# A change to a kernel

A Trainium2 kernel in raw Bass. Each change is traced through the code before it is run; then its result is given, and at the end why.

## The inputs

From the reference program:

~~~python
D_MODEL = 1024
BATCH = 1
SEQ = 256
DEPTH = 2
HEAD_DIM = 64
N_HEADS = 4
BRANCH_WIDTH = N_HEADS * HEAD_DIM
N_BRANCHES = 4
Q_BLOCK = 128
RMS_EPS = 1e-6
DSW_PATTERNS = ((128, 1), (512, 4), (2048, 16))
MLA_Q_RANK = 192
MLA_KV_RANK = 128
MLA_NOPE_DIM = 64
MLA_ROPE_DIM = 32
MLA_V_DIM = 64
ROPE_THETA = 10000.0
NSA_CMP_BLOCK = 32
NSA_CMP_STRIDE = 16
NSA_CMP_HIDDEN = 128
NSA_SEL_BLOCK = 64
NSA_TOP_N = 16
NSA_WINDOW = 512
NSA_KV_DIM = 64
NSA_FORCE_SCORE = 1e9
N_ALIBI_HEADS = 8
D_IN = sum(w for _, w in IN_SPLITS)
N_MIXERS = 2
N_ATTN_LAYERS = (DEPTH + 1) // 2
N_RWKV_LAYERS = DEPTH // 2
DA_HEADS = 8
DA_HEAD_DIM = D_MODEL // (2 * DA_HEADS)
DA_QBLOCK = 128
RMS_EPS_2 = 1e-5
RW_HEAD = 64
RW_HEADS = D_MODEL // RW_HEAD
RW_DECAY_LORA = max(32, int(round(1.8 * D_MODEL ** 0.5 / 32)) * 32)
RW_AAA_LORA = max(32, int(round(1.8 * D_MODEL ** 0.5 / 32)) * 32)
RW_MV_LORA = max(32, int(round(1.3 * D_MODEL ** 0.5 / 32)) * 32)
RW_GN_EPS = 64e-5
MOE_GROUPS = 4
def setup_inputs(seed=0):
    out = dict(first_inputs(seed))
    for name, value in second_inputs(seed + 1).items():
        if name != "x":
            out[name + "_2"] = value
    return out
def setup_inputs(seed=0):
    import zlib
    import numpy as np
    out = dict(_drawn_inputs(seed))
    spreads = {}
    factors = {'mla_q_norm': 7.563,
     'mla_kv_norm': 4.418,
     'nsa_b1': 8.0,
     'nsa_b2': 6.786,
     'b_merge': 8.0,
     'attn_subln_g_2': 6.259,
     'rw_w1_2': 8.0,
     'rw_w2_2': 8.0,
     'rw_a0_2': 5.66,
     'rw_k_k_2': 8.0,
     'rw_k_a_2': 7.034,
     'rw_lnx_g_2': 22.492,
     'rw_lnx_b_2': 24.318,
     'moe_rg_b_2': 8.0,
     'moe_re_b_2': 8.0}
    for name, (base, spread) in spreads.items():
        noise = np.random.default_rng([zlib.crc32(name.encode()), seed]).standard_normal(out[name].shape)
        drawn = base * np.exp(spread * noise) if base else spread * noise
        out[name] = __import__('jax').numpy.asarray(drawn.astype(out[name].dtype))
    for name, factor in factors.items():
        out[name] = (out[name] * factor).astype(out[name].dtype)
    return out
~~~

## The kernel

This version passes the check below. Parts that the changes do not touch are left out, as marked.

~~~python
import math
from contextlib import ExitStack
import numpy as np
import concourse.bass as bass
from concourse import mybir
F = mybir.dt.float32
ALU = mybir.AluOpType
ACT = mybir.ActivationFunctionType
AX = mybir.AxisListType.X
ADD, SUB, MUL, MAX, MIN = ALU.add, ALU.subtract, ALU.mult, ALU.max, ALU.min
P = 128
S = 256
D = 1024
NT = 2
KT = 8
# ... lines 16 to 24 left out
def tables():
    s = 2.0 ** -(np.arange(8) + 1.0)
    sl_a, sl_c = s[0::2], s[1::2]
    t = np.arange(S)
# ... lines 29 to 36 left out
        for tt in range(NT):
# ... lines 38 to 40 left out
    per_tile("bc", np.stack([np.where(dist >= 0, -sl_c[h] * dist, NEG) for h in HORD]))
    per_tile("cz", np.stack([causal] * 4))
    dc = t[:, None] - (np.arange(15) * 16 + 31)[None, :]
    cmp_b = np.full((NT, P, 4, 32), NEG)
    for u, h in enumerate(HORD):
        b = np.where(dc >= 0, -sl_c[h] * dc, NEG)
        cmp_b[:, :, u, :15] = b.reshape(NT, P, 15)
    for tt in range(NT):
        out[f"cm{tt}"] = cmp_b[tt].reshape(P, 128)
    strict = (t[:, None] < t[None, :]).astype(np.float64)
    out["st0"] = strict[:P, :]
    out["st1"] = strict[P:, P:]
    inv = 10000.0 ** (-np.arange(16) / 16.0)
    ang = (t[:, None] * inv[None, :]).reshape(NT, P, 16)
    for name, f in (("cos", np.cos), ("sin", np.sin)):
        v = f(ang).transpose(1, 0, 2)
        v = np.repeat(v[:, :, None, :], 4, axis=2).reshape(P, 8, 16)
        out[name] = np.concatenate([v, v], axis=1).reshape(P, 256)
    out["idn"] = np.eye(P)
# ... lines 60 to 66 stand in the diff
    out["mle"] = (a <= b).astype(float)
    out["m16"] = ((a < b) & (a // 16 == b // 16)).astype(float)
    out["n16"] = ((a > b) & (a // 16 == b // 16)).astype(float)
    out["m32"] = ((a < b) & (a // 16 != b // 16) & (a // 32 == b // 32)).astype(float)
    out["n32"] = ((a > b) & (a // 16 != b // 16) & (a // 32 == b // 32)).astype(float)
    out["m64"] = ((a < b) & (a // 32 != b // 32)).astype(float)
    out["n64"] = ((a > b) & (a // 32 != b // 32)).astype(float)
    out["mgt"] = (a > b).astype(float)
    out["i64"] = (a == b).astype(float)
    out["iog"] = np.tile(np.arange(4.0), (P, 1))
    out["ios"] = np.tile(np.arange(64.0), (P, 1))
    out["ioe"] = np.tile(np.arange(32.0), (P, 1))
    out["rst"] = np.tile((np.arange(S) % 64 != 0).astype(float), (P, 1))
    return {k: np.ascontiguousarray(v, np.float32) for k, v in out.items()}
FIRST_TABLES = ("ba0", "ba1", "bc0", "bc1", "cm0", "cm1", "st0", "cos", "sin", "upp")
class Queue:
    def __init__(self, name, sem, chained):
        self.name, self.sem, self.chained = name, sem, chained
        self.items, self.n, self.first = [], 0, []
    def add(self, fn, waits=(), inc=1, chain=None):
        waits = list(waits) + self.first
        self.first = []
        if (self.chained if chain is None else chain) and self.n:
            waits.append((self.sem, self.n))
        self.items.append((fn, waits, self.sem if inc else None, 1))
        self.n += 1 if inc else 0
        return (self.sem, self.n)
    def dma(self, out, in_, sem, waits=()):
        self.items.append((lambda e: e.dma_start(out, in_), list(waits) + self.first, sem, 16))
        self.first = []
    def last(self):
        return (self.sem, self.n)
    def ago(self, k):
        return (self.sem, self.n - k)
    def wait_for(self, eng, waits, seen):
        for w in waits:
            w = w() if callable(w) else w
            if w is None:
                continue
            s, v = w
            if v > seen.get(id(s), 0) and not (s is self.sem and not self.chained):
                eng.wait_ge(s, v)
                seen[id(s)] = v
    def split(self, flag, waits):
        self.outer, self.n0 = self.items, self.n
# ... lines 112 to 114 left out
    def other(self):
        self.yes, self.n1 = self.items, self.n
        self.items, self.n = [], self.n0
    def join(self):
        assert self.n == self.n1, (self.name, self.n - self.n0, self.n1 - self.n0)
        self.outer.append((self.fl[0], self.fl[1], (self.yes, self.items), None))
        self.items = self.outer
    def emit(self, eng, items=None, seen=None):
        seen = {} if seen is None else seen
        for fn, waits, sem, by in self.items if items is None else items:
            self.wait_for(eng, waits, seen)
            if by is None:
# ... lines 127 to 135 left out
            if sem is not None:
                ins.then_inc(sem, by)
class Chunk:
    def __init__(self, ap, tok):
        self.ap, self.tok, self.free = ap, tok, None
def program(nc, T, out, stop=None, dump=None):
    tabs = tables()
    with ExitStack() as ctx:
# ... lines 144 to 147 left out
        V = Queue("vector", sem("sv"), True)
        A = Queue("scalar", sem("sa"), True)
        G = Queue("gpsimd", sem("sg"), True)
        M = Queue("tensor", sem("sm"), False)
# ... lines 152 to 154 left out
        pfree = [[] for _ in range(4)]
        pnext = [0]
        def ps():
            i = pnext[0] % 4
            pnext[0] += 1
            return i, psum[i]
        def tt(q, o, a, b, op, *w, **k):
            return q.add(lambda e: e.tensor_tensor(o, a, b, op), w, **k)
        def ts(q, o, a, s1, s2, op0, op1, *w, **k):
            if op1 is None:
                return q.add(lambda e: e.tensor_scalar(o, a, s1, None, op0), w, **k)
            return q.add(lambda e: e.tensor_scalar(o, a, s1, s2, op0, op1), w, **k)
        def stt(o, a, s, b, op0, op1, *w, **k):
            return V.add(lambda e: e.scalar_tensor_tensor(out=o, in0=a, scalar=s, in1=b, op0=op0, op1=op1), w, **k)
        def red(o, a, op, *w, **k):
            return V.add(lambda e: e.tensor_reduce(o, a, AX, op), w, **k)
        def rec(o, a, *w, **k):
            return V.add(lambda e: e.reciprocal(o, a), w, **k)
        def cp(q, o, a, *w, **k):
            if q is A:
                return q.add(lambda e: e.activation(o, a, ACT.Copy), w, **k)
            return q.add(lambda e: e.tensor_copy(o, a), w, **k)
        def act(o, a, f, *w, bias=None, scale=1.0, acc=None, **k):
            kw = {"scale": scale}
            if bias is not None:
                kw["bias"] = bias
            if acc is not None:
                kw["accum_out"] = acc
            return A.add(lambda e: e.activation(o, a, f, **kw), w, **k)
        def ms(q, o, v, *w):
            return q.add(lambda e: e.memset(o, v), w)
        def mm(lst, *w):
            tok = None
            for n, (o, l, r, s0, s1) in enumerate(lst):
                end = n == len(lst) - 1
                tok = M.add(lambda e, o=o, l=l, r=r, s0=s0, s1=s1:
                            e.matmul(o, l, r, start=s0, stop=s1, skip_group_check=True),
                            w if n == 0 else (), inc=1 if end else 0)
            return tok
# ... lines 194 to 200 left out
        def barrier():
            toks = [q.last() for q in queues if q.n and q is not W]
            for q in (V, A, G, M):
                q.first += [t for t in toks if t[0] is not q.sem]
# ... lines 205 to 219 left out
        def load(*parts):
# ... lines 221 to 223 left out
            for j, (dst, src) in enumerate(parts):
                waits = []
                if j == 0 and old is not None:
                    waits = old if isinstance(old, list) else [lambda: old.free]
                W.dma(dst(ring[k]), src, rsem[k], waits)
# ... lines 229 to 235 left out
        def load_cols(ap, c0, w):
            c = load((cols(w, ap.shape[0] // P), wsrc(ap, c0, w)))
            c.v = c.ap[:, 0:ap.shape[0] // P * w].rearrange("p (k n) -> p k n", n=w)
            return c
        x = sb("x", 2 * D).rearrange("p (t d) -> p t d", t=NT)
        hb = sb("hb", 2 * D).rearrange("p (t d) -> p t d", t=NT)
        hT = sb("hT", 2 * D).rearrange("p (k s) -> p k s", k=KT)
        mT = sb("mT", 2 * D).rearrange("p (k s) -> p k s", k=KT)
# ... lines 244 to 246 left out
        def carve(w):
            a = arena[:, apos[0]:apos[0] + w]
            apos[0] += w
            assert apos[0] <= 21900, apos[0]
            return a
        s_c, s_f = sem("s_c"), sem("s_f")
        nload = {id(s_c): 0, id(s_f): 0}
        def start_load(dst, src, s=s_f):
            A.dma(dst, src, s)
            nload[id(s)] += 16
        tab = {}
# ... lines 258 to 266 left out
        vec = sb("vec", T["vecs"].shape[1])
        row = sb("row", T["rows"].shape[1])
        rw36 = sb("rw36", 2 * KT * 36).rearrange("p (l k n) -> p l k n", l=2, k=KT)
        lnr = [sb(f"lnr{i}", 2 * D).rearrange("p (a d) -> p a d", a=2) for i in range(1)]
# ... lines 271 to 282 left out
        A.first.append((rsem[1], 16))
# ... lines 284 to 308 left out
        VO, RO = vec_layout(), row_layout()
        def vcol(name, k=0, parts=slice(0, P)):
            o = VO[name] + k
            return vec[parts, o:o + 1]
# ... lines 313 to 346 left out
        def proj_T(lhs, rhs, nk, outs, *w):
            lst = []
            for o, c in outs:
                for k in range(nk):
                    lst.append((o, lhs[:, k, c], rhs[:, k, :], k == 0, k == nk - 1))
            return mm(lst, *w)
        def proj_tok(lhs, rhs, nk, o, c, *w):
            lst = []
            for t in range(NT):
                for k in range(nk):
                    lst.append((o[t], lhs[:, k, t * P:(t + 1) * P], rhs[:, k, c], k == 0, k == nk - 1))
            return mm(lst, *w)
# ... lines 359 to 361 left out
        def two(p, w):
            return p.rearrange("p (a n) -> p a n", a=2)[:, :, 0:w]
# ... lines 364 to 376 left out
        def exps4(t, mx, SL, guard):
            sm = sml(4)
            p4 = Pb[t][:, 0:4 * SL].rearrange("p (u n) -> p u n", u=4)
# ... lines 380 to 388 left out
        def attn4(score, scale, bias, vals, dst, fill, *w):
            got = {}
# ... lines 391 to 395 left out
            for t in (1, 0):
                p4, ri, tok = got[t]
# ... lines 398 to 425 left out
        def first_layer(l):
# ... lines 427 to 432 left out
            kT = carve(512).rearrange("p (j s) -> p j s", j=2)
# ... lines 434 to 460 left out
            def score_qk(q, k, t):
                SL = P * (t + 1)
# ... lines 463 to 467 left out
            def merge_gate(b, half, dst):
                c = load_cols(T["w_merge"][l, b], 512 * half, 512)
                def step(m):
# ... lines 471 to 475 left out
                    for n in range(2):
                        k = 2 * m + n
                        act(dst[:, k * 256:(k + 1) * 256], p[:, n * 256:(n + 1) * 256], ACT.Sigmoid, tok,
                            bias=vcol("bm", 32 * l + 8 * b + 4 * half + k))
# ... lines 480 to 482 left out
            def fill():
                b, half = gates_left.pop(0)
                step = merge_gate(b, half, sgates[b][:, 1024 * half:1024 * half + 1024])
# ... lines 486 to 510 left out
            barrier()
# ... lines 512 to 516 left out
            rT = carve(256).rearrange("p (k s) -> p k s", k=1)
# ... lines 518 to 554 left out
            e2 = cp(A, kT, p[:, 512:1024].rearrange("p (j s) -> p j s", j=2))
# ... lines 556 to 575 left out
            t1 = tmp[:, 0:256].rearrange("p (u n) -> p u n", u=16)
            x1, x2 = qk[:, :, 0:16], qk[:, :, 16:32]
# ... lines 578 to 594 left out
            def score_b(t):
                SL = P * (t + 1)
# ... lines 597 to 608 left out
            barrier()
# ... lines 610 to 621 left out
            blk = carve(480).rearrange("p (q n) -> p q n", q=32)
# ... lines 623 to 688 left out
            got = {}
# ... lines 690 to 697 left out
            for t in (1, 0):
                p4, ri, tok = got[t]
# ... lines 700 to 710 left out
            o4 = ob.rearrange("p t (h n) -> p (t h) n", h=4)
# ... lines 712 to 723 left out
            barrier()
# ... lines 725 to 763 left out
            i2, p2 = ps()
            tok = mm(lst, V.last(), *pfree[i])
            tok2 = mm([(p2[:, 0:512], tab["upp"], sp[1], True, True)], *pfree[i2])
# ... lines 767 to 787 left out
            for b in range(4):
                cb = load_cols(T["w_branch"][l, b], 0, D)
                for half in range(2):
                    i2, p2 = ps()
                    tok2 = proj_T(cb.v, yT[b], 2, [(p2[:, n * 256:(n + 1) * 256], slice((4 * half + n) * P, (4 * half + n + 1) * P))
                                                   for n in range(4)], cb.tok, A.last(), *pfree[i2])
                    cb.free = M.last()
                    if b < 3:
                        sg = sgates[b][:, 1024 * half:1024 * half + 1024]
                    else:
                        sg = sg3[half]
# ... lines 799 to 803 left out
                if b == 0:
                    sg3 = [tmp, Pb[1]]
                    for half in range(2):
                        step = merge_gate(3, half, sg3[half])
# ... lines 808 to 818 left out
            barrier()
# ... lines 820 to 849 left out
        def diff_attention():
            apos[0] = 0
            qT = carve(2048).rearrange("p (h s) -> p h s", h=8)
            kT = carve(2048).rearrange("p (h s) -> p h s", h=8)
# ... lines 854 to 881 left out
            for n in range(2):
                c = load_cols(wq, 2048 + 512 * n, 512)
                i, p = ps()
                o3 = p.rearrange("p (t n) -> p t n", t=NT)
# ... lines 886 to 890 left out
            def score(g, t):
                SL = P * (t + 1)
# ... lines 893 to 898 left out
            def front(g, t):
                SL = P * (t + 1)
                mx = scores4(t, score(g, t), SL, 0.125, tab[f"cz{t}"], False, *toks)
                return exps4(t, mx, SL, False)
            def back(g, t, p4, ri, tok):
                SL = P * (t + 1)
# ... lines 905 to 926 left out
            got = {}
# ... lines 928 to 942 left out
        def out_proj(w, srcT, lni, *wt):
# ... lines 944 to 953 left out
            barrier()
        def route(l, gates, sel):
# ... lines 956 to 992 left out
            e2 = carve(64).rearrange("p (t n) -> p t n", t=NT)
# ... lines 994 to 1007 left out
        def moe(l, lni):
# ... lines 1009 to 1021 left out
            sg = [carve(256).rearrange("p (k n) -> p k n", k=4) for _ in range(2)]
# ... lines 1023 to 1046 left out
            barrier()
            pg, pt = psum[2], psum[3]
            oh4, og4 = (a.rearrange("p (t e n) -> p t e n", t=NT, e=2) for a in (oh, og))
            def places(pr, *w):
                pr = min(pr, E // 2 - 1)
                e2 = slice(2 * pr, 2 * pr + 2)
                tt(V, oh4, bc(pos[:, :, e2].unsqueeze(3), [P, 2, 2, CAP]),
                   bc(tab["ios"].unsqueeze(1).unsqueeze(1), [P, 2, 2, CAP]), ALU.is_equal, *w)
                tt(V, og4, oh4, bc(gates[:, :, e2].unsqueeze(3), [P, 2, 2, CAP]), MUL)
            def gather(pr, buf, buf2, *w):
# ... lines 1057 to 1059 left out
                tok2 = tr([(buf2[:, t * P:(t + 1) * P], og[:, t * P:(t + 1) * P], idn) for t in range(NT)])
# ... lines 1061 to 1063 left out
                cp(A, ogT[pr % 2], buf2[:, 0:256], tok2)
                places(pr + 1, tok2)
            places(0)
            gather(0, psum[0], psum[1], V.last())
            for pr in range(E // 2):
                gu_c, dn_c = [], []
                for a in range(2):
                    wg = T["moe_w_gu_2"][l, 2 * pr + a]
                    gu_c.append([load_cols(wg, 0, 512), load_cols(wg, 512, 512)])
                for a in range(2):
                    dn_c.append(load_cols(T["moe_w_down_2"][l, 2 * pr + a], 0, D))
# ... lines 1075 to 1080 left out
                for a in range(2):
                    c0, c1 = gu_c[a]
                    lst = [(dst[:, n * 256:(n + 1) * 256], c.v[:, k, n * P:(n + 1) * P], hT[:, k, :], k == 0, k == KT - 1)
                           for dst, c in ((pg, c0), (pt, c1)) for n in range(4) for k in range(KT)]
                    tok = mm(lst, c0.tok, c1.tok, v_hid, a_all)
                    act(dsg, pg, ACT.Sigmoid, tok, V.last())
# ... lines 1087 to 1091 left out
                for a in range(2):
                    h3 = hid[a].rearrange("p (k s) -> p k s", k=4)
                    for t in range(NT):
# ... lines 1095 to 1097 left out
                        stt(acc[:, t, :], psum[t], gates[:, t, 2 * pr + a:2 * pr + a + 1], acc[:, t, :], MUL, ADD, tok)
                for _ in range(2):
                    mm([(pg[0:1, 0:1], idn[:, 0:1], idn[:, 0:1], True, True)], V.last())
                for _ in range(4):
                    act(pad[0:1], tab["one"][0:1, 0:1], ACT.Copy)
# ... lines 1103 to 1105 left out
                for a in range(2):
                    c0, c1 = gu_c[a]
                    o = pg[:, 512 * a:512 * a + 512]
                    lst = [(o[64 * m:64 * m + 64, :], xp[:, k, a * CAP:(a + 1) * CAP], c.v[:, k, :], k == 0, k == KT - 1)
                           for k in range(KT) for m, c in enumerate((c0, c1))]
# ... lines 1111 to 1115 left out
                for a in range(2):
                    o = psum[0][:, 512 * a:512 * a + 512]
                    tok = tr([(o[:, k * P:(k + 1) * P], gu[a][:, k * P:(k + 1) * P], idn) for k in range(4)], a_gu, v_all)
                    o4 = o.rearrange("p (k n) -> p k n", k=4)
                    act(sg[a], o4[:, :, 0:64], ACT.Sigmoid, tok)
                    tt(V, sg[a], sg[a], o4[:, :, 0:64], MUL, A.last())
                    tt(V, hs_[a], sg[a], o4[:, :, 64:128], MUL)
                v_hs = V.last()
                for n in range(2):
                    h = slice(n * 512, (n + 1) * 512)
# ... lines 1126 to 1128 left out
                for n in range(2):
                    h = slice(n * 512, (n + 1) * 512)
# ... lines 1131 to 1136 left out
                for a in range(2):
                    for c in gu_c[a]:
                        c.free = (M.sem, m0 + 1 + a)
                    dn_c[a].free = M.last()
            give_back()
            for k in range(4):
                pfree[k] = [V.last(), A.last()]
            dmp(f"moe{l}", acc)
            layer_norm(lambda t: acc[:, t, :], lni)
            barrier()
        def rwkv():
            apos[0] = 0
            def big():
                return carve(2048).rearrange("p (k s) -> p k s", k=KT)
            def flat(a):
                return a.rearrange("p k s -> p (k s)")
            rT, kT, kk, aT, Lc = (big() for _ in range(5))
            vt = carve(2048).rearrange("p (t n) -> p t n", t=NT)
            gt = carve(2048).rearrange("p (t n) -> p t n", t=NT)
            bon = carve(32).rearrange("p (t h) -> p t h", t=NT)
# ... lines 1157 to 1271 stand in the diff
            def half_of(a, c):
                return a.rearrange("p (u c n) -> p c u n", c=2, n=64)[64 * c:64 * c + 64, c]
            def rows_of(a, c):
                return u3(a)[64 * c:64 * c + 64]
# ... lines 1276 to 1295 stand in the diff
            ms(V, stb, 0.0)
            def mask(k, parts=slice(0, P)):
                return bc(tab[k][parts].unsqueeze(1), [parts.stop - parts.start, 16, 64])
            def spread(q, dst, src, t, *w):
                d5 = dst.rearrange("p (k c a n) -> p a k c n", k=KT, c=2, a=2)
                for hh in range(2):
                    h = slice(64 * hh, 64 * hh + 64)
                    tok = cp(q, d5[h, hh], src[h, :, t * P:(t + 1) * P].rearrange("p k (c n) -> p k c n", c=2), *w)
                return tok
            def pair(dst, lhs, rhs, t, m, *w):
                i, p = ps()
                r4 = rhs.rearrange("p (k c n) -> p k c n", k=KT, c=2)
                tok = mm([(p[64 * c:64 * c + 64, k * P:(k + 1) * P], lhs[:, k, t * P + 64 * c:t * P + 64 * c + 64],
                           r4[:, k, c, :], True, True) for k in range(KT) for c in range(2)], *w, *pfree[i])
                pfree[i] = [tt(V, u3(dst), u3(p), mask(m), MUL, tok)]
                return tok
            free = [zero] * 4
            place = (dict(a=0, b=2, r=1), dict(a=3, b=0, r=2))
            for t in range(NT):
                d, pl = B[t], place[t]
                ta = spread(A, bd[pl["a"]], aa, t, free[pl["a"]])
                tb = spread(A, bd[pl["b"]], bT, t, free[pl["b"]])
                t_r = spread(V, bd[pl["r"]], rT, t, free[pl["r"]])
                pair(d["N"], bT, bd[pl["a"]], t, "mlt", ta)
                free[pl["a"]] = pair(d["ak"], kT, bd[pl["a"]], t, "mlt")
                free[pl["b"]] = pair(d["D"], aa, bd[pl["b"]], t, "mgt", tb)
                pair(d["rb"], bT, bd[pl["r"]], t, "mle", t_r)
                free[pl["r"]] = pair(d["rk"], kT, bd[pl["r"]], t, "mle")
            for t in range(NT):
                d = B[t]
                d["nb"], d["db"] = (bd[1], bd[3]) if t == 0 else (bd[0], bd[2])
                fr = (free[1], free[3]) if t == 0 else (free[0], free[2])
                for src, dst, one, m, big_, f in ((d["N"], d["n"], d["Y"], "m16", d["nb"], fr[0]),
                                                  (d["D"], d["d"], d["X"], "n16", d["db"], fr[1])):
                    tok = tt(V, u3(dst), u3(src), mask(m), MUL)
                    for c in range(2):
                        tok2 = cp(A, half_of(big_, c), rows_of(dst, c), tok, f)
# ... lines 1333 to 1386 stand in the diff
                    for c in range(2):
                        h = slice(64 * c, 64 * c + 64)
# ... lines 1389 to 1416 stand in the diff
                for src, dst in ((bT, d["btok"]), (kT, d["ktok"])):
                    i, p = ps()
                    tok = tr([(p[:, k * P:(k + 1) * P], src[:, k, t * P:(t + 1) * P], idn) for k in range(KT)],
                             V.last(), A.last(), *pfree[i])
                    pfree[i] = [cp(A, dst, p, tok)]
            def blk_(a, c, u):
                return a[64 * c:64 * c + 64, u * 64:(u + 1) * 64]
            for t in range(NT):
                d = B[t]
                i, p = ps()
                tok = mm([(blk_(p, c, u), blk_(d["ak"], c, u), blk_(vt[:, t, :], c, u), True, True)
                          for u in range(16) for c in range(2)], V.last(), *pfree[i])
                pfree[i] = [cp(V, d["mv"], p, tok)]
            barrier()
            s3 = stb.rearrange("p (k a n) -> p k a n", k=KT, a=2)
            for t in range(NT):
                d, v_, y = B[t], vt[:, t, :], hb[:, t, :]
                mv, U = d["mv"], d["U"]
                for c in range(2):
                    rows = slice(64 * c, 64 * c + 64)
                    tk = slice(t * P + 64 * c, t * P + 64 * c + 64)
# ... lines 1438 to 1440 left out
                    i2, p2 = ps()
                    tok2 = mm([(p2[rows, k * P:(k + 1) * P], rT[:, k, tk], stb[:, k * P:(k + 1) * P], True, True)
                               for k in range(KT)], *pfree[i2])
                    pfree[i] = [tt(V, mv[rows], mv[rows], p[rows], ADD, tok)]
                    v_mv = V.last()
                    pfree[i2] = [cp(A, y[rows], p2[rows], tok2)]
                    i, p = ps()
                    tok = mm([(blk_(p, c, u), blk_(d["Y"], c, u), blk_(mv, c, u), True, True) for u in range(16)],
                             v_mv, *pfree[i])
                    pfree[i] = [cp(V, U[rows], p[rows], tok)]
                    i2, p2 = ps()
                    lst2 = []
                    for u in range(16):
                        k, hh = u // 2, u % 2
                        o = p2[64 * hh:64 * hh + 64, k * 64:(k + 1) * 64]
                        lst2.append((o, blk_(d["btok"], c, u), blk_(U, c, u), True, False))
                        lst2.append((o, blk_(d["ktok"], c, u), blk_(v_, c, u), False, True))
                    tok2 = mm(lst2, V.last(), *pfree[i2])
                    s2 = st.rearrange("p k n -> p (k n)")
                    tt(V, s2, s2, p2[:, 0:512], ADD, tok2)
                    pfree[i2] = [V.last()]
                    e = tt(V, st, st, bc(pc[:, :, 2 * t + c:2 * t + c + 1], [P, 8, 64]), MUL)
                    cp(A, s3[64:128, :, 1], st[64:128], e)
                    cp(V, s3[0:64, :, 0], st[0:64])
                    i, p = ps()
                    lst = []
                    for u in range(16):
                        lst.append((blk_(p, c, u), blk_(d["rb"], c, u), blk_(U, c, u), True, False))
                        lst.append((blk_(p, c, u), blk_(d["rk"], c, u), blk_(v_, c, u), False, True))
                    tok = mm(lst, *pfree[i])
                    pfree[i] = [tt(V, y[rows], y[rows], p[rows], ADD, tok, A.last())]
            for k in spare_k:
                rwait[k] = [V.last(), A.last(), M.last()]
                order.append(k)
            lnfree[0] = V.last()
            dmp("wkv", hb)
            r, rtok = rows_in(4)
            h16 = hb.rearrange("p t (h n) -> p (t h) n", h=16)
            sq = flat(rT).rearrange("p (u n) -> p u n", u=32)
            mu, va = carve(32), carve(32)
            red(mu, h16, ADD, M.last())
            ts(V, mu, mu, 1.0 / 64, None, MUL, None)
            tt(V, h16, h16, bc(mu.unsqueeze(2), [P, 32, 64]), SUB)
# ... lines 1484 to 1487 left out
            tt(V, hb, hb, bc(r[:, 0:1, :], [P, 2, D]), MUL, rtok)
            lnfree[0] = tt(V, hb, hb, bc(r[:, 1:2, :], [P, 2, D]), ADD)
            tt(V, sq, vt.rearrange("p t (h n) -> p (t h) n", h=16),
               bc(bon.rearrange("p t h -> p (t h)").unsqueeze(2), [P, 32, 64]), MUL)
            tt(V, h16, h16, sq, ADD)
            tt(V, hb, hb, gt, MUL)
            oT = kT
            e = to_T(hb, oT, V.last())
            out_proj(T["rw_w_o_2"][0], oT, 3, *e)
        s_o = sem("s_o")
        if stop is None or stop[0] != "l":
            final_norm()
            dmp("x1", x)
            if stop != "fn":
                diff_attention()
                dmp("xa", x)
                if stop != "da":
# ... lines 1505 to 1507 left out
                    if stop != "m0":
                        rwkv()
                        dmp("xr", x)
# ... lines 1511 to 1513 left out
        A.items.append((lambda e: None, [(s_o, 16)], None, 0))
        for d in dumps:
            A.items.append((lambda e: None, [d], None, 0))
        block = ctx.enter_context(nc.Block())
        @block.sync
        def _(eng):
            W.emit(eng)
        @block.gpsimd
        def _(eng):
            G.emit(eng)
        @block.scalar
        def _(eng):
            A.emit(eng)
        @block.tensor
        def _(eng):
            M.emit(eng)
        @block.vector
        def _(eng):
# ... lines 1532 to 1584 left out
def kernel(**inputs):
# ... lines 1586 to 1589 left out
    T = {k: nc.dram_tensor(f"in_{k}", a.shape, mybir.dt.from_np(a.dtype), kind="ExternalInput").ap() for k, a in arrays.items()}
# ... lines 1591 to 1594 left out
~~~

## The check

Each version is built for the chip and then run in the instruction-level simulator with its race detector on. The run must end, and the outputs must be finite and agree with the reference within bounds. A version can fail by a data race, a semaphore race, a deadlock, NaN or inf, wrong values, a read of memory that it has not written, or a refusal by the build. The simulator fills memory that was never written with NaN and refuses most reads of bytes that still belong to an earlier tile.

## Change 1, to the kernel above

~~~diff
--- before.py
+++ after.py
@@ -60,7 +60,8 @@
     i = np.arange(P)
     out["upp"] = (i[:, None] > i[None, :]).astype(float)
     out["one"] = np.ones((P, P))
-    out["blk"] = (i[:, None] // 64 == i[None, :] // 64).astype(float)
+    out["hnd32"] = (i[:, None] // 64 == np.arange(32)[None, :]).astype(float)
+    out["dnh"] = (i[:, None] % 32 == i[None, :] // 64).astype(float)
     out["hnd"] = (i[:, None] // 64 == np.arange(2)[None, :]).astype(float)
     a, b = i[:, None] % 64, np.arange(64)[None, :]
     out["mlt"] = (a < b).astype(float)
@@ -1157,115 +1158,124 @@
             pc = carve(32).rearrange("p (k c) -> p k c", k=KT)
             st = carve(512).rearrange("p (k n) -> p k n", k=KT)
             mark = apos[0]
-            xx, xm, lw = (big() for _ in range(3))
-            lo1 = carve(512)
+            xx, xa_, lw = (big() for _ in range(3))
+            xb_, xc_ = mT, hb.rearrange("p t d -> p (t d)").rearrange("p (k s) -> p k s", k=KT)
+            loT, om = carve(256), carve(8)
             xe = to_T(x, hT, V.last())
             ts(V, xx[:, :, 0:1], hT[:, :, 0:1], -1.0, None, MUL, None, *xe)
             tt(V, xx[:, :, 1:S], hT[:, :, 0:S - 1], hT[:, :, 1:S], SUB)
-            def mix(i):
+            def mix(i, dst, *w):
                 for k in range(KT):
-                    stt(xm[:, k, :], xx[:, k, :], vcol("mu", 8 * i + k), hT[:, k, :], MUL, ADD, M.last())
-                return V.last()
-            for n, d in ((0, rT), (1, kT)):
-                xw = mix(n)
+                    tok = stt(dst[:, k, :], xx[:, k, :], vcol("mu", 8 * i + k), hT[:, k, :], MUL, ADD, *w)
+                return tok
+            def proj(n, xw, src, d):
                 for half in range(2):
                     c = load_cols(T["rw_w_rkv_2"][0, n], 512 * half, 512)
                     i, p = ps()
-                    tok = proj_T(c.v, xm, KT, [(p[:, m * 256:(m + 1) * 256], slice(m * P, (m + 1) * P)) for m in range(4)],
+                    tok = proj_T(c.v, src, KT, [(p[:, m * 256:(m + 1) * 256], slice(m * P, (m + 1) * P)) for m in range(4)],
                                  c.tok, xw, *pfree[i])
-                    c.free = M.last()
+                    c.free = tok
                     pfree[i] = [cp(A, d[:, 4 * half:4 * half + 4, :], p.rearrange("p (k s) -> p k s", k=4), tok)]
-            xw = mix(2)
-            for half in range(2):
-                c = load_cols(T["rw_w_rkv_2"][0, 2], 512 * half, 512)
-                i, p = ps()
-                o3 = p.rearrange("p (t n) -> p t n", t=NT)
-                tok = proj_tok(xm, c.v, KT, [o3[:, t, :] for t in range(NT)], slice(0, 512), c.tok, xw, *pfree[i])
-                c.free = M.last()
-                pfree[i] = [cp(A, vt[:, :, 512 * half:512 * half + 512], o3, tok)]
+                return tok
+            xk, xw, xa = mix(1, xa_), mix(3, xb_), mix(4, xc_)
+            tk_ = proj(1, xk, xa_, kT)
             c = load((cols(288), T["lora1"].rearrange("(k p) n -> p k n", p=P)))
             lv = c.ap[:, 0:KT * 288].rearrange("p (k n) -> p k n", k=KT)
             c2 = load((lambda s: s[:, 0:1024], T["lora2"]), (lambda s: s[:, 1024:2048], T["rw_g2_2"][0, 0:128]),
                       (lambda s: s[0:32, 2048:3072], T["rw_g2_2"][0, 128:160]))
             lora2, g2a, g2b = c2.ap[:, 0:1024], c2.ap[:, 1024:2048], c2.ap[0:32, 2048:3072]
+            i, p = ps()
+            tw = mm([(p[0:64, 0:256], lv[:, k, 0:64], xb_[:, k, :], k == 0, k == 7) for k in range(KT)], c.tok, xw, *pfree[i])
+            ta = mm([(p[64:128, 512:768], lv[:, k, 64:128], xc_[:, k, :], k == 0, k == 7) for k in range(KT)], xa)
+            act(loT[0:64], p[0:64, 0:256], ACT.Tanh, tw)
+            e = cp(A, loT[64:128], p[64:128, 512:768], ta)
+            pfree[i] = [e]
+            for k in range(KT):
+                tkk = act(kk[:, k, :], kT[:, k, :], ACT.Copy, scale=vcol("kk", k))
+            xr = mix(0, xa_, tk_)
+            for base, dst, bias in ((0, lw, "w0"), (64, aT, "a0")):
+                for half in range(2):
+                    i, p = ps()
+                    tok = mm([(p[:, n * 256:(n + 1) * 256], lora2[base:base + 64, (4 * half + n) * P:(4 * half + n + 1) * P],
+                               loT[base:base + 64, :], True, True) for n in range(4)], e, c2.tok, *pfree[i])
+                    for n in range(4):
+                        t_ = act(dst[:, 4 * half + n, :], p[:, n * 256:(n + 1) * 256], ACT.Sigmoid, tok,
+                                 bias=vcol(bias, 4 * half + n))
+                    pfree[i] = [t_]
+            tq = tt(V, flat(Lc), flat(kk), flat(kk), MUL, tkk)
+            xg = mix(5, xb_, tw)
+            xv = mix(2, xc_, ta)
+            tr_ = proj(0, xr, xa_, rT)
+            tr_e = A.last()
+            i, p = ps()
+            tok = mm([(p[32 * (k % 4):32 * (k % 4) + 32, 512 * (k // 4):512 * (k // 4) + 256], tab["hnd32"], Lc[:, k, :], True, True)
+                      for k in range(KT)], tq, *pfree[i])
+            ln = xx[:, 0:2, :]
+            ts(V, ln, two(p, 256), 1e-24, None, MAX, None, tok)
+            pfree[i] = [V.last()]
+            act(ln, ln, ACT.Sqrt, V.last())
+            tl = rec(ln, ln, A.last())
+            tsum = tok
+            i, p = ps()
+            lst = [(p[:, 0:256], lv[:, k, 128:256], xb_[:, k, :], k == 0, k == 7) for k in range(KT)]
+            lst += [(p[0:32, 256:512], lv[:, k, 256:288], xb_[:, k, :], k == 0, k == 7) for k in range(KT)]
+            tg = tok = mm(lst, xg, *pfree[i])
+            c.free = M.last()
+            sg = xx[:, 2:4, :]
+            act(sg[:, 0, :], p[:, 0:256], ACT.Sigmoid, tok, xv)
+            e = act(sg[0:32, 1, :], p[0:32, 256:512], ACT.Sigmoid)
+            pfree[i] = [e]
+            for half in range(2):
+                i, p = ps()
+                tok = mm([(p[:, n * 256:(n + 1) * 256], tab["dnh"][32 * n:32 * n + 32, :], ln[32 * n:32 * n + 32, half, :], True, True)
+                          for n in range(4)], tl, *pfree[i])
+                k4 = flat(kk)[:, 1024 * half:1024 * half + 1024]
+                pfree[i] = [tt(V, k4, k4, p, MUL, tok)]
+            tkk = V.last()
+            for t in range(NT):
+                i, p = ps()
+                tok = mm([(p[:, n * 512:(n + 1) * 512], a[:, t * P:(t + 1) * P], b[:, n * 512:(n + 1) * 512], a is not sgb, a is sgb)
+                          for n in range(2) for sgb in (sg[0:32, 1, :],) for a, b in ((sg[:, 0, :], g2a), (sgb, g2b))],
+                         e, *pfree[i])
+                pfree[i] = [cp(A, gt[:, t, :], p, tok)]
+            c2.free = M.last()
+            tg2 = M.last()
+            for half in range(2):
+                c = load_cols(T["rw_w_rkv_2"][0, 2], 512 * half, 512)
+                i, p = ps()
+                o3 = p.rearrange("p (t n) -> p t n", t=NT)
+                tok = proj_tok(xc_, c.v, KT, [o3[:, t, :] for t in range(NT)], slice(0, 512), c.tok, xv, *pfree[i])
+                c.free = M.last()
+                pfree[i] = [cp(A, vt[:, :, 512 * half:512 * half + 512], o3, tok)]
             spare_k = [order.pop(0) for _ in range(3)]
             spare = [ring[k] for k in spare_k]
             for k in spare_k[0:2]:
                 zero = ms(G, ring[k], 0.0, lambda old=rwait[k]: old.free)
-            loT = lo1[:, 0:256]
-            xw = mix(3)
-            i, p = ps()
-            tok = mm([(p[0:64, 0:256], lv[:, k, 0:64], xm[:, k, :], k == 0, k == 7) for k in range(KT)], c.tok, xw, *pfree[i])
-            e = act(loT[0:64], p[0:64, 0:256], ACT.Tanh, tok)
-            pfree[i] = [e]
-            xw = mix(4)
-            i, p = ps()
-            tok = mm([(p[64:128, 0:256], lv[:, k, 64:128], xm[:, k, :], k == 0, k == 7) for k in range(KT)], xw, *pfree[i])
-            e = cp(A, loT[64:128], p[64:128, 0:256], tok)
-            pfree[i] = [e]
-            xw = mix(5)
-            i, p = ps()
-            lst = [(p[:, 0:256], lv[:, k, 128:256], xm[:, k, :], k == 0, k == 7) for k in range(KT)]
-            lst += [(p[0:32, 256:512], lv[:, k, 256:288], xm[:, k, :], k == 0, k == 7) for k in range(KT)]
-            tok = mm(lst, xw, *pfree[i])
-            c.free = M.last()
-            sg = xx[:, 0:2, :]
-            act(sg[:, 0, :], p[:, 0:256], ACT.Sigmoid, tok, V.last())
-            e = act(sg[0:32, 1, :], p[0:32, 256:512], ACT.Sigmoid)
-            pfree[i] = [e]
-            for t in range(NT):
-                i, p = ps()
-                tok = mm([(p[:, n * 512:(n + 1) * 512], a[:, t * P:(t + 1) * P], b[:, n * 512:(n + 1) * 512], a is not sgb, a is sgb)
-                          for n in range(2) for sgb in (sg[0:32, 1, :],) for a, b in ((sg[:, 0, :], g2a), (sgb, g2b))],
-                         e, c2.tok, *pfree[i])
-                pfree[i] = [cp(V, gt[:, t, :], p, tok)]
-            for base, dst, bias in ((0, lw, "w0"), (64, aT, "a0")):
-                for half in range(2):
-                    i, p = ps()
-                    tok = mm([(p[:, n * 256:(n + 1) * 256], lora2[base:base + 64, (4 * half + n) * P:(4 * half + n + 1) * P],
-                               loT[base:base + 64, :], True, True) for n in range(4)], A.last(), *pfree[i])
-                    for n in range(4):
-                        e = act(dst[:, 4 * half + n, :], p[:, n * 256:(n + 1) * 256], ACT.Sigmoid, tok,
-                                bias=vcol(bias, 4 * half + n))
-                    pfree[i] = [e]
-            c2.free = M.last()
-            ts(V, flat(lw), flat(lw), -math.exp(-0.5), None, MUL, None, A.last())
+            ts(V, om, vec[:, VO["ka"]:VO["ka"] + 8], -1.0, 1.0, MUL, ADD)
             for k in range(KT):
-                ts(V, kk[:, k, :], kT[:, k, :], vcol("kk", k), None, MUL, None)
-            tt(V, flat(xm), flat(kk), flat(kk), MUL, M.last())
-            for half in range(2):
-                i, p = ps()
-                tok = mm([(p[:, n * 512:(n + 1) * 512], tab["blk"], xm[:, 4 * half + 2 * n:4 * half + 2 * n + 2, :], True, True)
-                          for n in range(2)], V.last(), *pfree[i])
-                x4 = flat(xx)[:, 1024 * half:1024 * half + 1024]
-                ts(V, x4, p, 1e-24, None, MAX, None, tok)
-                pfree[i] = [V.last()]
-            act(flat(xx), flat(xx), ACT.Sqrt, V.last())
-            rec(flat(xx), flat(xx), A.last())
-            tt(V, flat(kk), flat(kk), flat(xx), MUL)
+                ts(V, xb_[:, k, :], aT[:, k, :], vcol("ka", k), om[:, k:k + 1], MUL, ADD, t_, tg)
+            tt(V, flat(kT), flat(xb_), flat(kT), MUL)
             for k in range(KT):
-                ts(V, xm[:, k, :], aT[:, k, :], vcol("ka", k), vcol("ka", k), MUL, SUB)
-            stt(flat(kT), flat(xm), 1.0, flat(kT), ADD, MUL)
+                stt(xa_[:, k, :], rT[:, k, :], vcol("rk", k), kT[:, k, :], MUL, MUL, tr_e)
+            i, p = ps()
+            tok = mm([(p[:, t * 512 + 2 * k:t * 512 + 2 * k + 2], xa_[:, k, t * P:(t + 1) * P], tab["hnd"], True, True)
+                      for t in range(NT) for k in range(KT)], V.last(), *pfree[i])
             for k in range(KT):
-                stt(xm[:, k, :], rT[:, k, :], vcol("rk", k), kT[:, k, :], MUL, MUL)
-            i, p = ps()
-            tok = mm([(p[:, t * 512 + 2 * k:t * 512 + 2 * k + 2], xm[:, k, t * P:(t + 1) * P], tab["hnd"], True, True)
-                      for t in range(NT) for k in range(KT)], V.last(), *pfree[i])
+                V.add(lambda e, k=k: e.tensor_tensor_scan(Lc[:, k, :], tab["rst"], lw[:, k, :], 0.0, MUL, ADD), [tsum])
+            dec = -math.exp(-0.5)
+            t1 = tt(V, flat(lw), flat(Lc), flat(lw), SUB)
             pfree[i] = [cp(V, bon, two(p, 16), tok)]
-            for k in range(KT):
-                V.add(lambda e, k=k: e.tensor_tensor_scan(Lc[:, k, :], tab["rst"], lw[:, k, :], 0.0, MUL, ADD))
-            act(flat(xx), flat(Lc), ACT.Exp, V.last())
-            tt(V, flat(rT), flat(rT), flat(xx), MUL, A.last())
+            e1 = act(flat(xx), flat(Lc), ACT.Exp, t1, tg2, scale=dec)
+            e3 = act(flat(xb_), flat(Lc), ACT.Exp, scale=-dec)
+            e2 = act(flat(lw), flat(lw), ACT.Exp, scale=dec)
+            tt(V, flat(aT), flat(aT), flat(kk), MUL)
+            tt(V, flat(rT), flat(rT), flat(xx), MUL, e1)
             cp(V, pc, xx.rearrange("p k (c s) -> p k c s", c=4)[:, :, :, 63])
-            tt(V, flat(lw), flat(Lc), flat(lw), SUB)
-            act(flat(xm), flat(lw), ACT.Exp, V.last(), M.last())
-            act(flat(xx), flat(Lc), ACT.Exp, V.last(), scale=-1.0)
-            tt(V, flat(kT), flat(kT), flat(xx), MUL, A.last())
-            tt(V, flat(aT), flat(aT), flat(kk), MUL)
-            tt(V, flat(aT), flat(aT), flat(xx), MUL)
-            stt(flat(kk), flat(kk), -1.0, flat(xm), MUL, MUL)
+            tt(V, flat(kT), flat(kT), flat(xb_), MUL, e3)
+            tt(V, flat(aT), flat(aT), flat(xb_), MUL)
+            stt(flat(kk), flat(kk), -1.0, flat(lw), MUL, MUL, e2)
+            barrier()
             bT, aa = aT, kk
-            barrier()
             apos[0] = mark
             def u3(a):
                 return a.rearrange("p (u n) -> p u n", n=64)
@@ -1276,20 +1286,17 @@
             hbf = hb.rearrange("p t d -> p (t d)")
             own = carve(5120)
             lf, hf, mf = flat(Lc), flat(hT), flat(mT)
-            pieces = [own[:, 1024 * m:1024 * m + 1024] for m in range(5)]
-            pieces += [f[:, 1024 * m:1024 * m + 1024] for f in (lf, hf, mf) for m in range(2)]
-            pieces.insert(2, lnr[0][:, 0, :])
+            ones = [own[:, 1024 * m:1024 * m + 1024] for m in range(5)]
+            ones.append(lnr[0][:, 0, :])
             stb = carve(1024)
             B = []
             for t in range(NT):
-                d = {"nd": (hbf if t else spare[2][:, 0:2048])}
-                d["N"], d["D"] = d["nd"][:, 0:1024], d["nd"][:, 1024:2048]
-                if t == 0:
-                    d["n"], d["Y"] = spare[2][:, 2048:3072], spare[2][:, 3072:4096]
-                else:
-                    d["n"], d["Y"] = pieces.pop(), pieces.pop()
-                for k in ("d", "X", "ak", "rb", "rk"):
-                    d[k] = pieces.pop()
+                d = {"nd": (hbf if t else spare[2][:, 0:2048]), "P": (hf if t else spare[2][:, 2048:4096]), "Q": (mf if t else lf)}
+                for two_, names in (("nd", "ND"), ("P", "nY"), ("Q", "dX")):
+                    for m in range(2):
+                        d[names[m]] = d[two_][:, 1024 * m:1024 * m + 1024]
+                for k in ("rb", "rk", "ak"):
+                    d[k] = ones.pop(0)
                 B.append(d)
             bd = [spare[m // 2][:, 2048 * (m % 2):2048 * (m % 2) + 2048] for m in range(4)]
             ms(V, st.rearrange("p k n -> p (k n)"), 0.0)
@@ -1333,54 +1340,33 @@
                     tt(V, u3(one), u3(dst), mask("i64"), ADD)
                 d["bd"] = tok2
                 d["st"] = V.last()
-            def prod(lhs, rhs, *w):
-                i, p = ps()
-                tok = mm([(p[:, u * 64:(u + 1) * 64], lhs[:, u * P:(u + 1) * P], rhs[:, u * 64:(u + 1) * 64], True, True)
-                          for u in range(16)], *w, *pfree[i])
-                return i, p, tok
-            for t in range(NT):
-                d = B[t]
-                i, p, tok = prod(d["db"], d["n"], d["bd"], d["st"])
-                i2, p2, tok2 = prod(d["nb"], d["d"])
-                tn = cp(V, d["n"], p, tok)
-                pfree[i] = [tn]
-                tokd = cp(V, d["d"], p2, tok2)
-                pfree[i2] = [tokd]
-                for src, dst, f in ((d["n"], d["nb"], tn), (d["d"], d["db"], tokd)):
-                    for c in range(2):
-                        d["bd"] = cp(A, half_of(dst, c), rows_of(src, c), f, tok2)
-                d["st"] = tokd
-            for step in range(2):
+            def prod(lhs, rhs, g, *w):
+                i, p = ps()
+                r4 = rhs.rearrange("p (m u n) -> p u m n", m=2, n=64)
+                o4 = p.rearrange("p (u m n) -> p u m n", m=2, n=64)
+                tok = mm([(o4[:, u - 8 * g], lhs[:, u * P:(u + 1) * P], r4[:, u], True, True)
+                          for u in range(8 * g, 8 * g + 8)], *w, *pfree[i])
+                return i, p.rearrange("p (u m n) -> p m u n", m=2, n=64), tok
+            for step in range(4):
                 for t in range(NT):
                     d = B[t]
                     w = [d["bd"], d["st"]]
                     for g in range(2):
-                        got = []
-                        for lhs, x1, x2 in ((d["db"], d["n"], d["Y"]), (d["nb"], d["d"], d["X"])):
-                            i, p = ps()
-                            lst = []
-                            for u in range(8 * g, 8 * g + 8):
-                                for m, x_ in enumerate((x1, x2)):
-                                    o = (u - 8 * g) * P + 64 * m
-                                    lst.append((p[:, o:o + 64], lhs[:, u * P:(u + 1) * P], x_[:, u * 64:(u + 1) * 64], True, True))
-                            got.append((i, p, mm(lst, *w, *pfree[i]), x1, x2))
-                            w = []
+                        us = slice(8 * g, 8 * g + 8)
+                        got = [prod(d["db"], d["P"], g, *w), prod(d["nb"], d["Q"], g)]
                         both = got[1][2]
-                        for (i, p, tok, x1, x2), big_ in zip(got, (d["nb"], d["db"])):
-                            p4 = p.rearrange("p (u m n) -> p u m n", m=2, n=64)
-                            us = slice(8 * g, 8 * g + 8)
-                            tn = cp(V, u3(x1)[:, us], p4[:, :, 0], tok)
-                            d["st"] = tt(V, u3(x2)[:, us], u3(x2)[:, us], p4[:, :, 1], ADD)
-                            pfree[i] = [d["st"]]
-                            for c in range(2):
-                                d["bd"] = cp(A, half_of(big_, c)[:, us], rows_of(x1, c)[:, us], tn, both)
-            for t in range(NT):
-                d = B[t]
-                i, p, tok = prod(d["db"], d["Y"], d["bd"], d["st"])
-                i2, p2, tok2 = prod(d["nb"], d["X"])
-                pfree[i] = [tt(V, d["Y"], d["Y"], p, ADD, tok)]
-                pfree[i2] = [tt(V, d["X"], d["X"], p2, ADD, tok2)]
-                d["st"], d["bd"] = V.last(), tok2
+                        for (i, p, tok), pw, inv, big_ in zip(got, "nd", "YX", ("nb", "db")):
+                            if step < 3:
+                                tn = cp(V, u3(d[pw])[:, us], p[:, 0], tok)
+                            if step:
+                                tn_ = tt(V, u3(d[inv])[:, us], u3(d[inv])[:, us], p[:, 1], ADD, tok)
+                            d["st"] = V.last()
+                            pfree[i] = [V.last()]
+                            if step < 3:
+                                for c in range(2):
+                                    d["bd"] = cp(A, half_of(d[big_], c)[:, us], rows_of(d[pw], c)[:, us], tn, both)
+                            else:
+                                d["bd"] = both
             for mn, md in (("m32", "n32"), (None, "n64")):
                 for t in range(NT):
                     d = B[t]
@@ -1389,28 +1375,33 @@
                         tt(V, half_of(d["db"], c), rows_of(d["D"], c), mask(md, h), MUL, d["bd"])
                         if mn:
                             tt(V, half_of(d["nb"], c), rows_of(d["N"], c), mask(mn, h), MUL)
-                    i, p, tok = prod(d["db"], d["Y"], V.last(), d["st"])
-                    pfree[i] = [cp(A, d["n"], p, tok)]
-                    d["c"] = A.last()
-                    if mn:
-                        i, p, tok2 = prod(d["nb"], d["X"])
-                        pfree[i] = [cp(V, d["d"], p, tok2)]
-                        d["c2"] = V.last()
-                    for c in range(2):
-                        d["b"] = cp(A, half_of(d["db"], c), rows_of(d["X"], c), tok)
-                        if mn:
-                            d["b"] = cp(A, half_of(d["nb"], c), rows_of(d["Y"], c), tok2)
+                    d["m"] = V.last()
                 for t in range(NT):
                     d = B[t]
-                    i, p, tok = prod(d["db"], d["n"], d["b"], d["c"])
-                    d["bd"] = tok
-                    if mn:
-                        i2, p2, tok2 = prod(d["nb"], d["d"], d["c2"])
-                        d["bd"] = tok2
-                    pfree[i] = [tt(V, d["Y"], d["Y"], p, ADD, tok, d["bd"])]
-                    if mn:
-                        pfree[i2] = [tt(V, d["X"], d["X"], p2, ADD)]
-                    d["st"] = V.last()
+                    w = [d["m"], d["st"]]
+                    for g in range(2):
+                        us = slice(8 * g, 8 * g + 8)
+                        i, p, tok = prod(d["db"], d["P"], g, *w)
+                        pfree[i] = [cp(V, u3(d["n"])[:, us], p[:, 1], tok)]
+                        for c in range(2):
+                            d["b"] = cp(A, half_of(d["db"], c)[:, us], rows_of(d["X"], c)[:, us], tok)
+                        if mn:
+                            i, p, tok = prod(d["nb"], d["Q"], g)
+                            pfree[i] = [cp(V, u3(d["d"])[:, us], p[:, 1], tok)]
+                            for c in range(2):
+                                d["b"] = cp(A, half_of(d["nb"], c)[:, us], rows_of(d["Y"], c)[:, us], tok)
+                        d["c"] = V.last()
+                for t in range(NT):
+                    d = B[t]
+                    got = []
+                    for g in range(2):
+                        us = slice(8 * g, 8 * g + 8)
+                        got = [("Y",) + prod(d["db"], d["P"], g, d["b"], d["c"])]
+                        if mn:
+                            got.append(("X",) + prod(d["nb"], d["Q"], g))
+                        for inv, i, p, tok in got:
+                            pfree[i] = [tt(V, u3(d[inv])[:, us], u3(d[inv])[:, us], p[:, 0], ADD, tok)]
+                    d["st"], d["bd"] = V.last(), M.last()
             for t in range(NT):
                 d = B[t]
                 d["mv"], d["U"], d["btok"], d["ktok"] = d["n"], d["X"], d["d"], bd[t][:, 0:1024]
~~~

### Trace

1. Hunks, in order.
 - Tables: `blk` (128 columns) goes; `hnd32` [128,32] and `dnh` [128,128] come.
 - Preparation in `rwkv`: `xm` becomes `xa_` (arena), `xb_` (mT) and `xc_` (hb). `loT` and `om` are carved, the projections are reordered, and norm sums are compact. `lw` stays unscaled, with the decay factor moved into Exp scales.
 - Solver buffers: pairs `nd`, `P`=(n,Y), `Q`=(d,X), and `ones` for rb, rk, ak.
 - Solver products: `prod` takes a group g and a pair. Four squaring steps replace 1+2+1.
 - Merge levels: the same products in two groups of eight.

2. Space. Up to `mark`: 5·2048 + 2·2048 + 32 + 32 + 512 = 14912. Then 3·2048 + 256 + 8 gives 21320, under 21900. After the reset, 5120 + 1024 ends at 21056, and `mu, va` at 21120. The tables grow by 32 columns, 128 B per partition. Other uses of `blk` would be in lines left out.

3. The mixes. `xk`, `xw` and `xa` go to three buffers. Could mT or hb still be read by the previous phase? `moe` ends in `barrier()`, which orders V, A, G and M. The overwrites: `xr = mix(0, xa_, tk_)` waits for the second half of projection 1, `xg` waits on `tw`, `xv` on `ta`. M completes in order, so each token covers the earlier reads.

4. Ring slots. Loads run rkv1 (2), lora1, lora2, rkv0 (2), rkv2 (2), and projection 0 now precedes the release of lora1. With four slots, rkv0 reuses the rkv1 slots. rkv2 half 0 waits for lora1 (`tg`), half 1 for `c2.free`; both releases precede their users on M. Five slots also work. The ring size is in lines left out. `old.free` is read through a lambda at emission, so late assignment is harmless.

5. The lora tile. `tw` writes `p[0:64, 0:256]`, bank 0; `ta` writes `p[64:128, 512:768]`, bank 1. The Tanh read of bank 0 may overlap `ta`, but in another bank. `pfree` gets the later A token, which covers both reads. The lw/aT matmuls wait on `e` and `c2.tok`, and each base and half takes its own PSUM tile, so row bases 0 and 64 do not share a bank.

6. Norm sums. Lc = kk² on V waits `tkk`. The `hnd32` matmul for k writes partitions 32·(k%4) to +31, columns 512·(k//4) to +255: k=0 quadrant 0 bank 0, k=3 quadrant 3 bank 0, k=7 quadrant 3 bank 1. Each uses all 128 rows and its own quadrant × bank, so starts do not erase one another. All 32 output rows are written: rows 0 and 1 hold sums, the rest 0. Do the zero rows produce inf? `MAX` with 1e-24 gives 1e-24, sqrt 1e-12, reciprocal 1e12, which is finite; `dnh` multiplies it by 0.

7. Expansion back to 128 partitions:
 `tab["dnh"][32 * n:32 * n + 32, :], ln[32 * n:32 * n + 32, half, :]` into `p[:, n * 256:(n + 1) * 256]`.
 Values: column j of `dnh` picks row 32n + j//64, which is the head of partition j in chunk 4·half+n. That is right.
 Where do the four writes go? n=0: rows 0..31 of the array, output bytes 0..1023, bank 0, all four quadrants. n=1: rows 32..63, bytes 1024..2047, also bank 0, all four quadrants. n=2 and n=3: rows 64.. and 96.., both in bank 1. So two different row tiles write one bank × quadrant in consecutive matmuls.
 What separates them? All four are in one `mm` list: waits only at item 0, increment only at item 3, and M is unchained. The Trainium skill (TensorE) says that matmuls on distinct row groups run concurrently with starts about 4 ns apart. In-order completion does not keep their writes apart. Its PSUM page says that different row tiles may not access one bank at the same time, that software must synchronise them, and that at 4 or more fp32 columns this raises the collision error. Here there are 256 columns.

8. Could this pattern exist harmlessly in the kept code? The `blk_` matmuls alternate rows 64c, but their outputs also sit at partitions 64c, so the quadrants differ. `lst2` keeps c fixed over its list, hence one row tile. `pair` and `prod` use all 128 rows. The removed `blk` matmul also had K=128. None of these printed cases puts two row tiles into one bank × quadrant, so the pattern at step 7 is new.

9. Remaining preparation. `ln` = xx[:, 0:2] is written after `xv` on chained V, and `sg` = xx[:, 2:4] waits `xv`. The Exp into xx waits `t1, tg2`; `tg2` follows both the `dnh` and gate matmuls, so the reads of `ln` and `sg` are finished. The scan into Lc waits `tsum`, after the sum matmuls read it. `xb_` is rewritten after `tg`. `xa_` is rewritten after `tr_e`, which follows projection 0. Exp into `xb_` comes after `t1`, behind the V read of `xb_`.
 The algebra: k·(a·ka + 1 − ka) is the old factor. The cumulative sum is linear, so scales dec and −dec reproduce the old exponents.

10. Zeroing. `zero` waits `old.free` of two slots. spare[2] is only written after `barrier()`, when M has passed its last use. This closes.

11. Squaring steps. `prod` reads `[u, m, n]` from a 2048-wide pair and writes 128 columns per u, eight u in 1024 columns, none crossing a bank. Step 0: n ← n², Y unchanged. Step 1: n ← n⁴, Y += n²Y. Step 2: n ← n⁸, Y += n⁴Y. Step 3: Y += n⁸Y. This is the old product.
 Can g=0's writes disturb g=1's reads? V and A touch u 0..7 while M reads u 8..15. The copies to `nb` and `db` wait `both`, the second product, and the next step waits the last A and V tokens. It closes.

12. Merge levels. The mask writes to `db` wait `d["bd"]`, the last M token. `p[:, 1]` is db·Y into n, then `p[:, 0]` is X·n added to Y; the X side mirrors it. Overwrites of `db` and `nb` wait the product that read the same u, and the second pass waits `d["b"], d["c"]`. Fine.

13. Weighing. Buffers, values, slots and solver tokens close. What remains is step 7: neighbouring unsynchronised row tiles in the same bank and quadrants, on every schedule, in both halves. The values would otherwise be right, so the expected report is a PSUM bank conflict. The doubt is whether the simulator tracks conflicts within TensorE.

Verdict before the run: it fails with a data race (chance of passing: 46 in 100).

### Result

The version failed with a data race.

~~~text
PsumBankConflict: PSUM bank conflict (core 0): PE WRITE(ps3) and the earlier PE WRITE(ps3) both use PSUM bank 6, partitions 0-31, and nothing orders them: the earlier instruction is PE instruction #3706 and engine PE is only synchronized with PE instructions through #3689. PSUM collision: two Tensor Engine matmuls from different row tiles (stationary operands at SBUF partitions 0 and 32, tiling mode 32x128) write the same PSUM bank quadrant (partitions 0-127 and 0-127) without ordering. The PE array runs different row tiles of one tiling mode concurrently; on trn2 this is NRT error 1004 (PSUM_COLLISION) at 4 or more fp32 columns per matmul and silently wrong sums at 1-2 columns.
Prior Instruction I-10984 :  PE Matmult wait:S[sa]>=464 out=[dt.float32@ps3_set:[[1024, 128], [1, 256]]] in=[dt.float32@arena_set+14912:[[21900, 32], [1, 256]], dt.float32@tcom_set+416:[[1542, 32], [1, 128]]] start_tensor_calc=True stop_tensor_calc=True tile_size=(32, 128) tile_position=(0, 0) 
Current Instruction I-10985 :  PE Matmult out=[dt.float32@ps3_set+256:[[1024, 128], [1, 256]]] in=[dt.float32@arena_set+715712:[[21900, 32], [1, 256]], dt.float32@tcom_set+49760:[[1542, 32], [1, 128]]] start_tensor_calc=True stop_tensor_calc=True tile_size=(32, 128) tile_position=(32, 0) 
~~~

## Trying a fix

Step 7 found this. I-10984 and I-10985 are n=0 and n=1 of the `dnh` list: stationary `tcom_set+416` and `+49760` (32 rows of 1542 later), outputs `ps3` columns 0 and 256, both in bank 6. Each row tile needs its own bank until evacuation.

~~~diff
--- before.py
+++ after.py
@@ -1226,10 +1226,11 @@
             e = act(sg[0:32, 1, :], p[0:32, 256:512], ACT.Sigmoid)
             pfree[i] = [e]
-            for half in range(2):
-                i, p = ps()
-                tok = mm([(p[:, n * 256:(n + 1) * 256], tab["dnh"][32 * n:32 * n + 32, :], ln[32 * n:32 * n + 32, half, :], True, True)
-                          for n in range(4)], tl, *pfree[i])
-                k4 = flat(kk)[:, 1024 * half:1024 * half + 1024]
-                pfree[i] = [tt(V, k4, k4, p, MUL, tok)]
+            for pr in range(4):
+                i, p = ps()
+                half, n0 = pr // 2, 2 * (pr % 2)
+                tok = mm([(p[:, (n - n0) * 512:(n - n0) * 512 + 256], tab["dnh"][32 * n:32 * n + 32, :],
+                           ln[32 * n:32 * n + 32, half, :], True, True) for n in (n0, n0 + 1)], tl, *pfree[i])
+                k2 = kk[:, 2 * pr:2 * pr + 2, :]
+                pfree[i] = [tt(V, k2, k2, two(p, 256), MUL, tok)]
             tkk = V.last()
             for t in range(NT):
~~~

Each PSUM tile now receives two row tiles, at columns 0 and 512, so one per bank; a later user of the tile waits through `pfree` for the multiply. Chunks 2·pr and 2·pr+1 keep their values. No SBUF is added. Two more `ps()` calls shift the rotation, which `pfree` follows. The main risk is a later fault in the solver or the values that this early stop hid. Chance of passing: 85 in 100.

The patched version passed the check.

The pass confirms the cause and the patch: no PE write conflict and no later fault was reported, though the patched version was not run on a chip. The patch cures the fault. The compact sums and the 32-row `dnh` products stay; it gives up doing each half in one PSUM tile with one multiply, so four tiles and four multiplies replace two of each. "Each row tile needs its own bank" is too strong: a semaphore wait between the two writes would also do.

## Why change 1 failed

The deciding rule is in the message and on the Trainium skill's PSUM page: different row tiles may not access one PSUM bank at the same time, and software must synchronise them. Before the change, each `blk` product used all 128 rows and filled its own bank, so that step had no second row tile. A run on a chip would be harmed: for two row tiles of one tiling mode in one bank and quadrant, the same page reports the collision, error 1004, at 4 or more fp32 columns per matmul, and here there are 256.

The trace in hindsight. The verdict before the run was right, though by a narrow margin. Step 7 decided it, with the pair, the columns and the missing order. The result settles the doubt of step 13: the checker does track conflicts between two PE writes. Step 4 rested on a ring size in left-out lines, as it says itself, and it gives no slot-by-slot argument for "Five slots also work". Step 8 omits the kept `g2a`/`g2b` products, which put 128-row and 32-row operands into one bank; the rule in the message concerns row tiles of one tiling mode, and the patched version keeps those products and passes.

To carry over. When a change cuts a matmul's contraction to slices of fewer than 128 rows at different start partitions, map each output to its PSUM bank and quadrant, and check that no two different row tiles of one tiling mode write the same bank and quadrant without a semaphore wait or an explicit drain between them.
